# A change to a kernel

A Trainium2 kernel in Tile. Each change is traced through the code before it is run; then its result is given, and at the end why.

## The inputs

From the reference program:

~~~python
D_MODEL = 1024
BATCH = 1
SEQ = 256
DEPTH = 2
GRID_W = 64
CTX_LEN = 256
EPS = 1e-6
ROPE_BASE = 10000.0
ATTN_BLOCK = 128
A_HEADS = 4
A_DK = 128
A_DV = 128
A_WIDTH = A_HEADS * A_DK
HGRN_CHUNK = 16
B_HEADS = 4
B_HALF = 64
B_DV = 2 * B_HALF
B_WIDTH = B_HEADS * B_DV
EVEN_IN = 5 * A_WIDTH + 3 * B_WIDTH
C_HEADS = 16
C_KV_HEADS = 4
C_HEAD_DIM = 64
C_WINDOW = 128
ODD_IN = (C_HEADS + 2 * C_KV_HEADS) * C_HEAD_DIM
N_EXPERTS = 16
N_GROUPS = 4
EXPERTS_PER_GROUP = N_EXPERTS // N_GROUPS
TOP_K = 2
D_EXPERT = 1024
MOE_BLOCK = 128
N_EVEN = (DEPTH + 1) // 2
N_ODD = DEPTH // 2
F32 = jnp.float32
HEAD_DIM = 64
ATT_HEADS = D_MODEL // HEAD_DIM
ATT_WIDTH = ATT_HEADS * HEAD_DIM
ROT_DIM = HEAD_DIM // 4
ROPE_THETA = 500000.0
DILATED_PATTERNS = ((128, 1), (512, 4), (2048, 16))
MAX_REACH = 2048
Q_BLOCK = 128
SSM_WIDTH = D_MODEL // 2
SSM_GROUP = 16
SSM_GROUPS = SSM_WIDTH // SSM_GROUP
SSM_STATE = 64
POOL_WIDTH = 2 * D_MODEL
POOL_WINDOWS = (2, 4, 8, 16)
RMS_EPS = 1e-6
def setup_inputs(seed=0):
    out = dict(first_inputs(seed))
    for name, value in second_inputs(seed + 1).items():
        if name != "x":
            out[name + "_2"] = value
    return out
def setup_inputs(seed=0):
    import zlib
    import numpy as np
    out = dict(_drawn_inputs(seed))
    spreads = {}
    factors = {'hgrn_lb_logits': 8.0,
     'hgrn_onorm_g': 3.212,
     'swa_sink': 8.0,
     'ssm_a_re_2': 200.0,
     'ssm_glu_b_2': 8.0,
     'ssm_a_im_2': 33.768,
     'ssm_log_dt_2': 39.192,
     'ssm_b_re_2': 46.664,
     'ssm_b_im_2': 46.32,
     'ssm_c_re_2': 47.344,
     'ssm_c_im_2': 46.896}
    for name, (base, spread) in spreads.items():
        noise = np.random.default_rng([zlib.crc32(name.encode()), seed]).standard_normal(out[name].shape)
        drawn = base * np.exp(spread * noise) if base else spread * noise
        out[name] = __import__('jax').numpy.asarray(drawn.astype(out[name].dtype))
    for name, factor in factors.items():
        out[name] = (out[name] * factor).astype(out[name].dtype)
    return out
~~~

## The kernel

This version passes the check below. Parts that the changes do not touch are left out, as marked.

~~~python
import itertools
import math
from contextlib import ExitStack
import numpy as np
import concourse.bass as bass
import concourse.tile as tile
from concourse import mybir
from concourse._compat import with_exitstack
from concourse.bass import ds
F32 = mybir.dt.float32
F32R = mybir.dt.float32r
BF16 = mybir.dt.bfloat16
# ... lines 13 to 15 left out
OP = mybir.AluOpType
AX = mybir.AxisListType
P = 128
D = 1024
NE = 16
# ... lines 21 to 25 left out
def _consts():
# ... lines 27 to 50 left out
    cosb = np.ones((P, 256))
# ... lines 52 to 75 left out
class Kern:
    NW = 14
    NS = 3
    def __init__(self, ctx, tc, a, out, dbg=None):
        self.ctx, self.tc, self.nc, self.a, self.out, self.dbg = ctx, tc, tc.nc, a, out, dbg or {}
        nc = self.nc
        C = self.C = ctx.enter_context(tc.tile_pool(name="C", bufs=1))
        self.R = ctx.enter_context(tc.tile_pool(name="R", bufs=1))
# ... lines 84 to 91 left out
        self.K["ones"] = on
        self.ones = C.tile([P, P], F32, name="ones_f")
        nc.gpsimd.memset(self.ones, 1.0)
# ... lines 95 to 145 left out
    def wload(self, W, k0, kn, c0, cn):
        t = self.W.tile([P, 2048], F32, name="wch", tag="w")
        v = t[:, :kn * cn].rearrange("p (k c) -> p k c", k=kn)
        self.last_dma = self.nc.sync.dma_start(v, W.rearrange("(k p) c -> p k c", p=P)[:, k0:k0 + kn, c0:c0 + cn]).ins
        return v
    def split(self, v, perm=False):
# ... lines 152 to 162 left out
        else:
            self.last_h = nc.scalar.copy(h, v).ins
            self.last_l = e.tensor_tensor(l, v, h.bitcast(F32), op=OP.subtract).ins
# ... lines 166 to 179 left out
    def mm3(self, out, lh, ll, rh, rl, first, last, chk=False):
# ... lines 181 to 183 left out
        self.last_m = m(out, ll, rh, start=False, stop=last, skip_group_check=chk).ins
    def feat(self, outs, W, K, c0, x, xs, cn=512, perm=False, chk=False, it=None):
        for k, h, l in it or self.rows(W, K, c0, cn, perm):
            xh, xl = x(k)
            for i, o in enumerate(outs):
                cs = slice(i * P, (i + 1) * P)
                self.mm3(o, h[:, cs], l[:, cs], xh[:, xs], xl[:, xs], k == 0 and not (chk and i % 2), k == K - 1, chk)
    def tokm(self, outs, W, K, c0, x, ts, cn=512, chk=False):
        for k, h, l in self.rows(W, K, c0, cn):
            xh, xl = x(k)
            for i, (o, t) in enumerate(zip(outs, ts)):
                sl = slice(t * P, (t + 1) * P)
# ... lines 196 to 213 left out
    def rstd_rows(self, tiles, n, junk):
# ... lines 215 to 217 left out
        for i, x in enumerate(tiles):
            for h in range(2):
# ... lines 220 to 223 left out
                self.last_sq = nc.scalar.activation(j, src, AF.Square, accum_out=ss[:, i, h:h + 1]).ins
# ... lines 225 to 233 left out
    def row_squares(self, ss, tiles, after=None):
        for c in range(2):
            for t, x in enumerate(tiles):
                j = self.wk.tile([P, 512], F32, name="sq", tag="t2", bufs=self.t2b)
                with self.tc.issue_after(after) if after else ExitStack():
                    self.last_sq = self.nc.scalar.activation(j, x[:, c * 512:(c + 1) * 512], AF.Square, accum_out=ss[:, t, c:c + 1]).ins
# ... lines 240 to 281 left out
    def ada_group(self, layer, i, bank=False):
# ... lines 283 to 286 left out
        for k in range(8):
            w = self.wload(W, k, 1, i * 2048, 2048)
            if not bank:
                pm = ps.tile([P, 512], F32, name="pm", tag="tp", bufs=self.tpb)
            elif k == 0:
                pm = ps.tile([P, 512], F32, name="pm", tag="mm", bufs=2)
            for j in range(4):
                nc.tensor.matmul(pm[32 * j:32 * j + 32, :], self.scT[:, k, :], w[:, 0, j * 512:(j + 1) * 512],
                                 start=not bank or k == 0, stop=not bank or k == 7)
            if not bank or k == 7:
                nc.vector.tensor_tensor(M, M, pm, op=OP.add)
# ... lines 298 to 334 left out
    def ada_first(self, f):
        nc, wk, ps = self.nc, self.wk, self.ps
        W = self.a["ada_w"][0][:, :2048].rearrange("(k p) (v c) -> p k v c", p=P, v=2)
        pm = ps.tile([P, 512], F32, name="pm", tag="tp", bufs=self.tpb)
        for k in range(0, 8, 4):
# ... lines 340 to 342 left out
            for i in range(4):
                nc.tensor.matmul(pm[32 * i:32 * i + 32, :], self.scT[:, k + i, :], w[:, i].rearrange("p v c -> p (v c)"), start=k == 0, stop=k == 4)
        return pm
    def ada_first_T(self, pm, f):
        nc, wk, ps = self.nc, self.wk, self.ps
        M = wk.tile([P, 512], F32, name="M", tag="M", bufs=1)
        nc.vector.tensor_copy(M, pm)
# ... lines 350 to 356 left out
        cs = slice(2 * f, 2 * f + 2)
# ... lines 358 to 364 left out
    def norm_T(self, xs, A, B, hT, rstd, pool=False):
        dg = self.norm_rows(rstd, "dg", 1)
        for q in range(0, 8, 2):
            self.norm_evac(self.norm_turn(xs, dg, q, "tp", self.tpb), A, B, *(t[:, q:q + 2] for t in hT), q, pool)
    def norm_rows(self, rstd, tag, bufs):
        dg = self.wk.tile([P, 2, P], F32, name="dg", tag=tag, bufs=bufs)
        for i in range(2):
            self.last_dg = self.nc.vector.tensor_scalar(dg[:, i], self.ident, rstd[:, i:i + 1], None, op0=OP.mult).ins
# ... lines 373 to 379 left out
    def norm_evac(self, tp, A, B, hi, lo, q, pool):
        nc = self.nc
        t = self.wk.tile([P, 2, 256], F32, name="nt", tag="t2", bufs=self.t2b)
        for k in range(2):
            c = slice(q + k, q + k + 1)
            self.last_nt = nc.scalar.activation(t[:, k], tp[:, k].rearrange("p i c -> p (i c)"), AF.Identity, bias=B[:, c], scale=A[:, c]).ins
        nc.vector.tensor_copy(hi, t)
        e = nc.gpsimd if pool else nc.vector
        self.last_lo = e.tensor_tensor(lo, t, hi.bitcast(F32), op=OP.subtract).ins
# ... lines 389 to 393 left out
    def gain_T(self, xs, A, hT, banks, after=None):
        nc = self.nc
        for k in range(8):
# ... lines 397 to 402 left out
            with self.tc.issue_after(after) if after else ExitStack():
                self.last_nt = nc.scalar.mul(hi, src, A[:, k:k + 1]).ins
            self.last_lo = nc.vector.scalar_tensor_tensor(lo, src, A[:, k:k + 1], hi.bitcast(F32), op0=OP.mult, op1=OP.subtract).ins
    def along(self, r, tag, bufs):
# ... lines 407 to 411 left out
        nc.tensor.matmul(tp, self.ones, dg, start=True, stop=True)
# ... lines 413 to 415 left out
    def router_prep(self, layer, NT):
# ... lines 417 to 421 left out
        for r in range(nr):
# ... lines 423 to 434 left out
            nc.tensor.matmul(sp[:, r, :], self.ones, s1, start=True, stop=True)
# ... lines 436 to 438 left out
        self.NT = NT
    def router_half(self, c, lp, order):
        nc, ps, wk = self.nc, self.ps, self.wk
        cs = slice(c * 512, (c + 1) * 512)
# ... lines 443 to 445 left out
        for r in order:
            xt = wk.tile([P, 4, 256], F32, name="xrT", tag="g4", bufs=self.g4b)
            for i in range(2):
# ... lines 449 to 453 left out
                sq = nc.scalar.activation(j, X[:, cs], AF.Square, accum_out=self.rss[:, 2 * r + i, c:c + 1]).ins
                with self.tc.issue_after(sq):
                    self.last_xt = nc.scalar.copy(xt[:, :, i * P:(i + 1) * P], tp).ins
# ... lines 457 to 460 left out
    def x_gain(self):
        u = [self.W.tile([P, 2, D], F32, name="xg", tag="w") for _ in range(2)]
        self.XG = [u[t // 2][:, t % 2] for t in range(4)]
        for c in range(2):
            cs = slice(c * 512, (c + 1) * 512)
            for t in range(4):
                self.nc.gpsimd.tensor_tensor(self.XG[t][:, cs], self.X[t][:, cs], self.rows2[t // 2][:, 1, cs], op=OP.mult)
    def router_end(self, lp):
        nc, ps, wk, NT = self.nc, self.ps, self.wk, self.NT
# ... lines 470 to 476 left out
        self.rstd = self.C.tile([P, NT], F32, name="rstd", tag="rstd", bufs=1)
        nc.vector.tensor_copy(self.rstd, rs)
# ... lines 479 to 481 left out
        for r in range((NT + 1) // 2):
            l = self.lg[:, 2 * r:2 * r + 2]
            self.last_lg = nc.vector.tensor_tensor(l, l, self.SB[:, r:r + 1, :].to_broadcast([P, 2, NE]), op=OP.add).ins
        self.aff = self.C.tile([P, NT, NE], F32, name="aff", tag="aff", bufs=1)
        self.last_af = nc.scalar.activation(self.aff, self.lg, AF.Sigmoid).ins
    def layer0(self):
        nc, tc, a = self.nc, self.tc, self.a
        with ExitStack() as st:
# ... lines 490 to 511 left out
            all_ = slice(0, 512)
            self.ada_first_setup()
            for r in range(2):
                rstd = self.rstd_rows(xs[2 * r:2 * r + 2], D, [hk[1][r][:, 2 * (j // 2):2 * (j // 2) + 2, 256 * (j % 2):256 * (j % 2) + 256] for j in range(4)])
                for t in range(2):
                    nc.vector.tensor_scalar(xs[2 * r + t], xs[2 * r + t], rstd[:, t:t + 1], None, op0=OP.mult)
            def quarter(f):
                pm = self.ada_first(f)
# ... lines 520 to 527 left out
                self.ada_first_T(pm, f)
# ... lines 529 to 555 left out
            def tok_seg(c0, evac, tags="mu"):
                for f in range(2):
# ... lines 558 to 560 left out
                    for t in range(4):
                        evac(t, slice(f * 256, f * 256 + 256), o[t])
            Y = [self.R.tile([P, D], F32, name="Y", tag="big", bufs=5) for _ in range(4)]
            g = [Y[t][:, 512:] for t in range(4)]
            def ev_q(h, pm):
                s = wk.tile([P, 512], F32, name="sgq", tag="t2", bufs=self.t2b)
                nc.scalar.activation(s, pm, AF.Sigmoid)
                nc.vector.scalar_tensor_tensor(HU[h][:, 0], pm, 128 ** -0.5, s, op0=OP.mult, op1=OP.mult)
            def ev_g(t, cs, pm):
                s = wk.tile([P, 256], F32, name="sgg", tag="t2", bufs=self.t2b)
                nc.scalar.activation(s, pm, AF.Sigmoid)
                nc.vector.tensor_tensor(g[t][:, cs], pm, s, op=OP.mult)
            for h in range(4):
                ev_q(h, q0[h])
            with tc.issue_after(self.last_h), tc.issue_after(self.last_lo):
# ... lines 576 to 578 left out
            feat_seg(512, lambda h, pm: nc.scalar.activation(HU[h][:, 1], pm, AF.Sigmoid))
            v = v8(self.unit("vh"))
            tok_seg(1536, lambda t, cs, pm: nc.vector.tensor_copy(v[:, t, cs], pm))
            feat_seg(1024, lambda h, pm: nc.scalar.activation(HU[h][:, 2], pm, AF.Sigmoid))
            with tc.issue_after(self.last_h), tc.issue_after(self.last_l):
# ... lines 584 to 589 left out
            def rope_ev(dst):
                def f(h, pm):
                    nc.scalar.copy(dst[:, h], pm)
# ... lines 593 to 598 left out
            tok_seg(3584, lambda t, cs, pm: nc.scalar.copy(va[:, t, cs], pm))
# ... lines 600 to 603 left out
            for t in range(4):
                def evac(q, m, tp):
                    sl = slice(t * P, (t + 1) * P)
# ... lines 607 to 616 left out
            for c in range(2):
                cs = slice(c * 512, (c + 1) * 512)
                o = [ps.tile([P, 512], F32, name="mm", tag="mm" if c and t < 2 else "up", bufs=2 if c and t < 2 else 4) for t in range(4)]
                for k, h, l in self.rows(W2, 8, c * 512):
                    xh, xl = x(k)
                    for t in range(4):
                        ts = slice(t * P, (t + 1) * P)
# ... lines 624 to 682 left out
    def hgrn(self, HU, v, Y, S2):
# ... lines 684 to 692 left out
        for h in range(4):
            o_ps = None
            st = []
            for d in range(2):
# ... lines 697 to 704 left out
                rv = slice(None, None, -1 if d else 1)
# ... lines 706 to 758 left out
            for t in range(4):
                vt = v[:, t, h * P:(h + 1) * P]
                last = []
# ... lines 762 to 838 left out
    def route(self, NT, CB):
# ... lines 840 to 844 left out
        cmp=w.tile([P,NT*5,16],F32,name="cmp",tag="cmp",bufs=1)
        nc.gpsimd.memset(cmp,0.0)
        self_rb=self.rb.rearrange("p (g x) -> p g x",g=4)[:,None].to_broadcast([P,NT,4,4])
        with tc.issue_after(self.last_st):
            nc.vector.tensor_tensor(sel,aff.rearrange("p t (g x) -> p t g x",g=4),self_rb,op=OP.add)
        pr=w.tile([P,NT,4,6],F32,name="pr",tag="pr",bufs=1)
        nc.vector.tensor_tensor(pr[:,:,:,0:2],sel[:,:,:,0:2],sel[:,:,:,2:4],op=OP.add)
        nc.vector.tensor_tensor(pr[:,:,:,2:5],sel[:,:,:,0:3],sel[:,:,:,1:4],op=OP.add)
        nc.vector.tensor_tensor(pr[:,:,:,5:6],sel[:,:,:,0:1],sel[:,:,:,3:4],op=OP.add)
        nc.vector.tensor_reduce(sel5[:,:,4],pr,axis=AX.X,op=OP.max)
        s=sel5.rearrange("p t g x -> p (t g) x")
        for d in range(1,4):
            e=5*(3-d)+1
            nc.vector.tensor_tensor(cmp[:,:,d:d+e:5],s[:,:,:4-d],s[:,:,d:],op=OP.is_ge)
            nc.vector.tensor_tensor(cmp[:,:,4*d:4*d+e:5],s[:,:,d:],s[:,:,:4-d],op=OP.is_gt)
        wins=w.tile([P,NT,5,4],F32,name="wins",tag="wins",bufs=1)
        nc.vector.tensor_reduce(wins.rearrange("p t g x -> p (t g) x"),cmp.rearrange("p g (i j) -> p g i j",i=4),axis=AX.X,op=OP.add)
        gs=w.tile([P,NT,4],F32,name="gs",tag="gs",bufs=1)
        nc.vector.tensor_scalar(gs,wins[:,:,4],3.0,None,op0=OP.is_equal)
        oh=w.tile([P,2,NT,NE],F32,name="oh",tag="oh",bufs=1)
        for r in range(2):
            nc.vector.scalar_tensor_tensor(oh[:,r].rearrange("p t (g x) -> p t g x",g=4),wins[:,:,:4],3.0-r,gs[:,:,:,None].to_broadcast([P,NT,4,4]),
                                           op0=OP.is_equal,op1=OP.mult)
        gm=w.tile([P,NT],F32,name="gm",tag="gm",bufs=1)
        mk=w.tile([P,NT,NE],BF16,name="mk",tag="mk",bufs=1)
        nc.vector.tensor_tensor(mk,oh[:,0],oh[:,1],op=OP.add)
        tmp=w.tile([P,2,NT,NE],F32,name="tmpr",tag="tmpr",bufs=1)
        nc.vector.tensor_tensor(tmp,oh,aff[:,None].to_broadcast([P,2,NT,NE]),op=OP.mult)
        wts=w.tile([P,2,NT],F32,name="wts",tag="wts",bufs=1)
        pp=ps.tile([P,NT+1,NE],F32,name="pp",tag="tp",bufs=self.tpb)
        for t in range(NT):
            nc.tensor.matmul(pp[:,t,:],consts['tri'],mk[:,t,:],start=True,stop=(t==0))
            for u in range(t):
                nc.tensor.matmul(pp[:,t,:],consts['ones'],mk[:,u,:],start=False,stop=(u==t-1))
        for t in range(NT):
            nc.tensor.matmul(pp[:,NT,:],consts['ones'],mk[:,t,:],start=(t==0),stop=(t==NT-1))
        pos=w.tile([P,NT,NE],F32,name="pos",tag="pos",bufs=1)
        nc.vector.tensor_copy(pos,pp[:,:NT,:])
        cnt=w.tile([1,NE],I32,name="cnt",tag="cnt",bufs=1)
        nc.vector.tensor_copy(cnt,pp[:1,NT,:])
        mx=w.tile([1,1],F32,name="mx",tag="mx",bufs=1)
        nc.vector.tensor_reduce(mx,pp[:1,NT,:],axis=AX.X,op=OP.max)
        mxi=w.tile([1,1],I32,name="mxi",tag="mxi",bufs=1)
        nc.vector.tensor_copy(mxi,mx)
        pm=w.tile([P,NT,NE],F32,name="posm",tag="posm",bufs=1)
        nc.vector.scalar_tensor_tensor(pm,pos,1.0,mk,op0=OP.add,op1=OP.mult)
        nc.vector.tensor_scalar(pm,pm,-1.0,None,op0=OP.add)
        oh_=w.tile([P,NT,NE,CB],BF16,name="ohb",tag="ohb",bufs=1) if CB==64 else None
        ip=ps.tile([P,NE,5],F32,name="ip",tag="tp" if CB==128 else "U",bufs=self.tpb if CB==128 else 1)
        idx=w.tile([P,NE],I32,name="idx",tag="idx",bufs=1) if CB==128 else None
        tokf=w.tile([P,NE],F32,name="tokf",tag="tokf",bufs=1)
        wrow=w.tile([P,NE],F32,name="wrow",tag="wrow",bufs=1)
        mov=self.mov[:,:NT]
        def weights():
            nc.vector.tensor_reduce(wts,tmp,axis=AX.X,op=OP.add)
            nc.vector.tensor_tensor(gm,wts[:,0],wts[:,1],op=OP.add)
            nc.vector.reciprocal(gm,gm)
            nc.vector.tensor_tensor(wts,wts,gm[:,None].to_broadcast([P,2,NT]),op=OP.mult)
            we=w.tile([P,2,NT,NE],F32,name="we",tag="tmpr",bufs=1)
            nc.vector.tensor_tensor(we,oh,wts[:,:,:,None].to_broadcast([P,2,NT,NE]),op=OP.mult)
            v=we[:,0]
            nc.vector.tensor_tensor(v,v,we[:,1],op=OP.add)
            for i in range(3):
                nc.vector.tensor_copy(mov[:,:,:,2+i],v)
                if i<2:
                    nc.vector.tensor_tensor(v,v,mov[:,:,:,2+i],op=OP.subtract)
        def onehot(e):
            oc=[]
            for t in range(NT):
                o=oh_[:,t,e] if CB==64 else w.tile([P,P],BF16,name="ohs",tag="ohs",bufs=12)
                nc.vector.tensor_scalar(o,consts['iota'][:,:CB],pm[:,t,e:e+1],None,op0=OP.is_equal)
                oc.append(o)
            return oc
        def select(e,oc,cols):
            for t in range(NT):
                for p in range(0,P,CB):
                    nc.tensor.matmul(ip[p:p+CB,e,cols],oc[t],mov[:,t,e,cols],start=(t==0),stop=(t==NT-1))
        def tokens(es):
            nc.vector.tensor_reduce(tokf[:,es],ip[:,es,0:2],axis=AX.X,op=OP.add)
            if idx is not None:
# ... lines 925 to 931 stand in the diff
        R=dict(idx=idx,wts=wts,cnt=cnt,mxi=mxi,tokf=tokf,wrow=wrow,oh=oh_)
        def rest():
            weights()
            if CB==64:
                select(0,ones[0],slice(2,5))
                for e in ((1,4),(4,8),(8,16)):
                    others(*e)
            else:
                others(0,4)
            tm2=w.tile([P,2,NT,NE],F32,name="tmpq",tag="tmpr",bufs=1)
            nc.vector.tensor_tensor(tm2,oh,pos[:,None].to_broadcast([P,2,NT,NE]),op=OP.mult)
            pl=w.tile([P,2,NT],F32,name="pl",tag="pl",bufs=1)
            nc.vector.tensor_reduce(pl,tm2,axis=AX.X,op=OP.add)
            nc.vector.tensor_tensor(tm2,oh,consts['eid'][:,None,None,:].to_broadcast([P,2,NT,NE]),op=OP.mult)
            ex=w.tile([P,2,NT],F32,name="ex",tag="ex",bufs=1)
            nc.vector.tensor_reduce(ex,tm2,axis=AX.X,op=OP.add)
            inn=w.tile([P,2,NT],F32,name="inn",tag="inn",bufs=1)
            nc.vector.tensor_scalar(inn,pl,float(CB),None,op0=OP.is_lt)
            R.update(ex=ex,pl=pl,inn=inn)
        if CB==64:
            ones={0:onehot(0)}
            select(0,ones[0],slice(0,2))
            tokens(slice(0,1))
            ones[1]=onehot(1)
# ... lines 956 to 962 stand in the diff
        nc.vector.scalar_tensor_tensor(ng,ex,float(NE-self.NS),inn,op0=OP.is_lt,op1=OP.mult)
        ds_=w.tile([P,2,NT],F32,name="dsf",tag="dsf",bufs=1)
        nc.vector.scalar_tensor_tensor(ds_,ex,float(CB),pl,op0=OP.mult,op1=OP.add)
        zr=float((NE-self.NS)*CB)
        nc.vector.scalar_tensor_tensor(ds_,ds_,-zr,ng,op0=OP.add,op1=OP.mult)
        dest=w.tile([P,2,NT],I32,name="dest",tag="dest",bufs=1)
        nc.vector.tensor_scalar(dest,ds_,zr,None,op0=OP.add)
        R.update(dest=dest,others=others)
        return R
    def ffn(self, layer, NT, CB, rs, after, side=None):
        nc, tc, a = self.nc, self.tc, self.a
        wg, wu, wd = a["moe_w_gate"][layer], a["moe_w_up"][layer], a["moe_w_down"][layer]
        with ExitStack() as st:
            self.ps = ps = st.enter_context(tc.tile_pool(name="psM%d" % layer, bufs=1, space=bass.MemoryType.PSUM, reuse_waits="tile"))
            self.wk = wk = st.enter_context(tc.tile_pool(name="wkM%d" % layer, bufs=1, reuse_waits="tile"))
            big = CB == 128
            self.tpb = 2 if big else 1
            self.t2b = 2
            self.ygb = 4
            h2d = tc.dram_tile([NT * P, D], F32, name="h2d%d" % layer)
            xs = self.X[:NT]
            if big:
                yd = tc.dram_tile([(NE - self.NS) * CB + 1, D], F32, name="yd%d" % layer)
                self.xu = [self.unit("xu%d" % i, F32R).rearrange("p (b k c) -> p b k c", b=2, k=8) for i in range(2)]
# ... lines 987 to 1003 stand in the diff
                self.last_st = self.last_lg
                self.gs2 = (self.GT[layer, 0], self.ST[layer, 0])
                self.rb3 = wk.tile([P, NT, 3, P], BF16, name="rb3", bufs=1)
                rp = wk.tile([P, NT], BF16, name="rp", bufs=1)
                rr = wk.tile([P, NT], F32, name="rr", bufs=1)
                for i in range(3):
                    v = rr if i else self.rstd
                    for t in range(NT):
                        with tc.issue_after(self.last_af):
                            if i + t == 0:
                                tc.keep_in_program_order(nc.scalar.preload_act_table_set("silu_and_others"))
                            nc.scalar.mul(self.rb3[:, t, i], self.ones, v[:, t:t + 1])
                    if i < 2:
                        nc.gpsimd.tensor_copy(rp, v)
                        self.last_p = nc.gpsimd.tensor_tensor(rr, v, rp, op=OP.subtract).ins
            if big:
                tc.keep_in_program_order(nc.scalar.preload_act_table_set("silu_and_others"))
            R = self.route(NT, CB)
            g2 = {}
            def gates2():
                u = self.W.tile([P, 2, D], F32, name="g2", tag="w")
                for i, r in enumerate(sorted(set(rs))):
                    nc.sync.dma_start(u[:, i], self.md[layer][r, 3:4, :].to_broadcast([P, D]))
                    g2[r] = u[:, i]
            if not big:
                self.g2 = wk.tile([P, 512], F32, name="g2", bufs=1)
                for c in range(2):
                    with tc.issue_after(self.last_p):
                        nc.gpsimd.dma_start(self.g2[64 * c:64 * c + 64], self.md[layer][0, 3:4, c * 512:(c + 1) * 512].to_broadcast([64, 512]))
            def add(t, y):
                f = y[0]
                nc.gpsimd.tensor_tensor(f, f, y[1], op=OP.add)
                nc.gpsimd.tensor_tensor(f, f, g2[rs[t]], op=OP.mult)
                nc.gpsimd.tensor_tensor(xs[t], xs[t], f, op=OP.add)
            def add1(t, f):
                if big:
                    g = g2[rs[t]]
                else:
                    g = self.ou[0][:, D:]
                    if t == 0:
                        nc.sync.dma_start(g, self.md[layer][0, 3:4, :].to_broadcast([P, D]))
                nc.gpsimd.tensor_tensor(f, f, g, op=OP.mult)
                nc.vector.tensor_tensor(xs[t], xs[t], f, op=OP.add)
            def add_ps(t, c, o, n):
                cs = slice(c * 512, (c + 1) * 512)
                if big:
                    if n % 2 == 0:
                        self.fs = wk.tile([P, 2, 512], F32, name="fs", tag="s", bufs=1)
                    f = self.fs[:, n % 2]
                    nc.vector.tensor_tensor(f, o, g2[rs[t]][:, cs], op=OP.mult)
                    (nc.gpsimd if n % 2 else nc.vector).tensor_tensor(xs[t][:, cs], xs[t][:, cs], f, op=OP.add)
                    self.squares(t, c)
                else:
                    nc.vector.tensor_tensor(xs[t][:, cs], xs[t][:, cs], o, op=OP.add)
            if not big:
                nc.gpsimd.tensor_tensor(self.fpg, self.fpg, self.preg[:, 0], op=OP.mult)
            if big:
                self.nss = self.C.tile([P, 4, 2], F32, name="nss", tag="rss", bufs=1)
            over = lambda: self.overflow(NT, CB, wg, wu, wd, h2d, R, self.K, add1)
            if big:
                self.run_moe(NT, wg, wu, wd, h2d, yd, R, gates2, add, add_ps, over, after)
            else:
                self.run_small(NT, wg, wu, wd, R, add_ps, over, after, side)
# ... lines 1067 to 1079 stand in the diff
        x = (self.xu[0][:, 0], self.xu[0][:, 1])
        for q in range(0, 8, 4):
            self.split_evac(x[0][:, q:q + 4], x[1][:, q:q + 4], o[:, q:q + 4])
        return x
    def gather(self, CB, h2d, idx, e, slot=0):
        nc, w, ps, ident = self.nc, self.wk, self.ps, self.ident
        if CB == 128:
            u = self.xu[slot % 2]
            xh, xl = u[:, 0], u[:, 1]
            xg = w.tile([P, D], F32, name="xg", tag="xg", bufs=1)
            nc.gpsimd.indirect_dma_start(out=xg[:], out_offset=None, in_=h2d[:, :], in_offset=bass.IndirectOffsetOnAxis(ap=idx[:, e:e + 1], axis=0))
            for q in range(2):
                tp = ps.tile([P, 4, P], F32, name="tp", tag="tp", bufs=self.tpb)
                for c in range(4):
                    nc.tensor.transpose(tp[:, c, :], xg[:, (q * 4 + c) * P:(q * 4 + c + 1) * P], ident)
                self.split_evac(xh[:, q * 4:q * 4 + 4, :], xl[:, q * 4:q * 4 + 4, :], tp)
            return (xh, xl)
        xT = w.tile([P, 8, CB], F32, name="xT", tag="xT", bufs=2)
        xg = w.tile([P, 512], F32, name="xg", tag="s", bufs=2)
        nc.gpsimd.indirect_dma_start(out=xg[:], out_offset=None, in_=h2d.rearrange("t (h c) -> (t h) c", h=2), in_offset=bass.IndirectOffsetOnAxis(ap=idx[:, e:e + 1], axis=0))
        tp = ps.tile([P, 4, P], F32, name="tp", tag="tp", bufs=self.tpb)
        for c in range(4):
            nc.tensor.transpose(tp[:, c, :], xg[:, c * P:(c + 1) * P], ident)
        nc.vector.tensor_copy(xT.rearrange("p (h c) s -> p c h s", h=2), tp.rearrange("p c (h s) -> p c h s", h=2))
        return xT
    def mm(self, CB, out, x, load, mid=None):
        nc = self.nc
        for k0 in range(0, 8, 2):
            v = load(k0)
            if CB == 64 and not isinstance(v, list):
                v = [v[:, i] for i in range(2)]
            if mid and k0 == 4:
                mid()
            for k in range(k0, k0 + 2):
                if CB == 128:
                    h, l = self.split(v[:, k - k0:k - k0 + 1])
                    for f in range(2):
                        cs = slice(f * 512, (f + 1) * 512)
                        self.mm3(out[:, f], x[0][:, k], x[1][:, k], h[:, 0, cs], l[:, 0, cs], k == 0, k == 7)
                else:
                    for f in range(2):
                        self.last_m = nc.tensor.matmul(out[f * 64:f * 64 + 64, :], x[:, k, :], v[k - k0][:, f * 512:(f + 1) * 512],
                                                       start=(k == 0), stop=(k == 7)).ins
    def gate(self, CB, xT, lg, mid=None):
        nc, w, ps = self.nc, self.wk, self.ps
        shp = [P, 2, 512] if CB == 128 else [P, 512]
        G = ps.tile(shp, F32, name="G", tag="G", bufs=1)
        self.mm(CB, G, xT, lg, mid)
        s = w.tile(shp, F32, name="s", tag="s", bufs=1 if CB == 128 else 2)
        if CB == 128:
            for h in range(2):
                nc.scalar.activation(s[:, h], G[:, h], AF.Silu)
        else:
            self.last_s = nc.scalar.activation(s, G, AF.Silu).ins
        return s
    def up(self, CB, s, xT, lu):
        nc, ps = self.nc, self.ps
        U = ps.tile([P, 2, 512] if CB == 128 else [P, 512], F32, name="U", tag="U", bufs=1)
        self.mm(CB, U, xT, lu)
        if CB == 128:
            for h in range(2):
                nc.vector.tensor_tensor(s[:, h], s[:, h], U[:, h], op=OP.mult)
        else:
            self.last_v = nc.vector.tensor_tensor(s, s, U, op=OP.mult).ins
    def gu(self, CB, xT, lg, lu):
        s = self.gate(CB, xT, lg)
        self.up(CB, s, xT, lu)
        return s
    def hidden_T(self, CB, s):
        nc, w, ps, ident = self.nc, self.wk, self.ps, self.ident
        if CB == 128:
            hT = (self.hu[:, 0], self.hu[:, 1])
            for q in range(2):
                tp = ps.tile([P, 4, P], F32, name="tp", tag="tp", bufs=self.tpb)
                for c in range(4):
                    nc.tensor.transpose(tp[:, c, :], s[:, q, c * P:(c + 1) * P], ident)
                self.split_evac(hT[0][:, q * 4:q * 4 + 4, :], hT[1][:, q * 4:q * 4 + 4, :], tp)
        else:
            hT = w.tile([P, 8, CB], F32, name="hTe", tag="hTe", bufs=1)
            tp = ps.tile([P, 4, P], F32, name="tp", tag="tp", bufs=self.tpb)
# ... lines 1160 to 1163 left out
    def down(self, CB, s, ld, store, wr=None, hT=None):
# ... lines 1165 to 1172 left out
        if wr is not None:
            nc.vector.tensor_scalar(y[:, 0], Y[:, 0], wr, None, op0=OP.mult)
            nc.scalar.mul(y[:, 1], Y[:, 1], wr)
# ... lines 1176 to 1181 left out
    def run_moe(self, NT, wg, wu, wd, h2d, yd, R, gates2, add, add_ps, over, after):
        nc, tc, w, ps, CB = self.nc, self.tc, self.wk, self.ps, P
# ... lines 1184 to 1187 left out
        def onehot(i):
            for t in range(NT):
                f = w.tile([P, 1], F32, name="tokt", tag="tokt", bufs=2)
                nc.vector.tensor_scalar(f, R["tokf"][:, n0 + i:n0 + i + 1], -float(P * t), None, op0=OP.add)
                nc.vector.tensor_scalar(ohT[0][:, i * NT + t], self.K["iota"], f, None, op0=OP.is_equal)
        def parts(i, c, Y):
            wr = R["wrow"][:, n0 + i:n0 + i + 1]
            nc.scalar.mul(ys[i][:, c], Y[:, c], wr)
            nc.vector.scalar_tensor_tensor(ys[i][:, 2 + c], Y[:, c], wr, ys[i][:, c].bitcast(F32), op0=OP.mult, op1=OP.subtract)
        def sums(c, first, last):
            for i in range(0, NT, 2):
# ... lines 1199 to 1201 left out
                for q in range(first, last):
# ... lines 1203 to 1206 left out
                if last == self.NS:
# ... lines 1208 to 1210 left out
        xT = R["x0"]
# ... lines 1212 to 1215 left out
        for e in range(NE - 1):
            xn = self.gather(CB, h2d, R["idx"], e + 1, e + 1)
            self.up(CB, s, xT, ld(wu[e]))
            if 4 + 3 * e < NE:
                with tc.issue_after(self.last_l), tc.issue_after(self.last_m):
# ... lines 1221 to 1230 left out
            else:
# ... lines 1232 to 1240 left out
                onehot(e - n0)
# ... lines 1242 to 1246 left out
        onehot(self.NS - 1)
# ... lines 1248 to 1253 left out
        for c in range(2):
            cs = slice(c * 512, (c + 1) * 512)
# ... lines 1256 to 1265 left out
    def run_small(self, NT, wg, wu, wd, R, add_ps, over, after, side=None):
        nc, w, ps, CB = self.nc, self.wk, self.ps, 64
        ld = lambda W: (lambda k: self.pre.pop(0) if self.pre else self.wload(W, k, 2, 0, D))
        acc = [[ps.tile([P, 512], F32, name="acc", tag="acc", bufs=2 * NT) for _ in range(2)] for _ in range(NT)]
        def rows(e):
# ... lines 1271 to 1283 left out
            gain, shift = (v[:, :, None].to_broadcast([P, 8, CB]) for v in self.gs2)
            nc.vector.tensor_tensor(xT, tp, rc[:, None, :].to_broadcast([P, 8, CB]), op=OP.mult)
            nc.vector.tensor_tensor(xT, xT, gain, op=OP.mult)
            self.last_v = nc.vector.tensor_tensor(xT, xT, shift, op=OP.add).ins
            return xT
        def sums(e, Y):
# ... lines 1290 to 1299 left out
            def f():
                for c in range(2):
                    for t in range(NT):
                        r = slice(64 * c, 64 * c + 64)
# ... lines 1304 to 1316 left out
        with self.tc.issue_after(first):
# ... lines 1318 to 1352 left out
    def side_step(self, side):
        with self.tc.issue_after(self.last_v), self.tc.issue_after(self.last_p):
            return next(side, True) is None
    def overflow(self, NT, CB, wg, wu, wd, h2d, R, consts, add):
        nc,w,tc=self.nc,self.wk,self.tc
        CO=NT*P-CB; nb=CO//CB
        with ExitStack() as late:
            for i in self.late:
                late.enter_context(tc.issue_after(i))
            mreg=nc.values_load(R['mxi'][:1,0:1],min_val=0,max_val=NT*P)
        with tc.If(mreg>CB):
# ... lines 1364 to 1368 left out
            if CB==64:
                for t in range(NT):
# ... lines 1371 to 1373 left out
                    nc.vector.tensor_scalar(h,h,self.rstd[:,t:t+1],None,op0=OP.mult)
# ... lines 1375 to 1450 left out
    def x_parts(self, c):
        nc = self.nc
        cs = slice(c * 512, (c + 1) * 512)
# ... lines 1454 to 1460 left out
    def layer1(self):
        nc, tc, a = self.nc, self.tc, self.a
        with ExitStack() as st:
# ... lines 1464 to 1469 left out
            rstd = self.rstd_of(self.nss, 4)
            for r in (1, 0):
                self.norm_T(self.X[2 * r:2 * r + 2], self.AT[1, r], self.BT[1, r], hT[r], rstd[:, 2 * r:2 * r + 2])
# ... lines 1473 to 1484 left out
            behind = tc.issue_after(self.last_dg)
            behind.__enter__()
            for k, h, l in self.rows(W, 8, 1024):
                f, e = k == 0, k == 7
                for r in (1, 0):
                    xh, xl = hT[r][0][:, k], hT[r][1][:, k]
                    for i in range(2):
                        cs = slice(i * P, (i + 1) * P)
                        self.mm3(up[i][:, 256 * r:256 * r + 256], h[:, cs], l[:, cs], xh, xl, f and r == 1, e, True)
                    for t in range(2):
                        ts = slice(t * P, (t + 1) * P)
# ... lines 1496 to 1503 left out
            def queries(s):
                b = [ps.tile([P, 2, 256], F32, name="qb", tag="mm", bufs=2) for _ in range(2)]
                self.feat([b[i // 2][:, i % 2] for i in range(4)], W, 8, s * 512, lambda k: (hT[0][0][:, k], hT[0][1][:, k]),
                          slice(0, 256), perm=True, chk=True)
# ... lines 1508 to 1513 left out
            def attend(s, t, beside={}):
# ... lines 1515 to 1554 left out
                sl = slice(t * P, (t + 1) * P)
# ... lines 1556 to 1558 left out
            def out_weights(c, q):
                cs = slice(c * 512, (c + 1) * 512)
# ... lines 1561 to 1565 left out
            def out_half(c, q, ws=None):
                if q == 0:
                    o[:] = [ps.tile([P, 512], F32, name="mm", tag="up", bufs=4) for _ in range(2)]
                for k0, (h, l) in zip(range(0, 4, 2), ws or out_weights(c, q)):
                    for k in range(2):
                        j = 4 * q + k0 + k
                        for t in range(2):
                            ts = slice(t * P, (t + 1) * P)
# ... lines 1574 to 1582 left out
            for c in range(2):
                cs = slice(c * 512, (c + 1) * 512)
                if c:
                    out_half(c, 0)
                    lp = ps.tile([P, 512], F32, name="lp", tag="mm", bufs=2)
                    with tc.issue_after(self.last_h):
# ... lines 1589 to 1600 left out
            with tc.issue_after(self.last_xt):
# ... lines 1602 to 1659 left out
    def ssm_prep(self):
# ... lines 1661 to 1723 left out
        for c in range(2):
            nc.gpsimd.memset(Bx[c], 0.0)
            for g in range(2):
                pp = slice(64 * g, 64 * g + 64)
# ... lines 1728 to 1739 left out
        for c, nm in enumerate(("ssm_c_re_2", "ssm_c_im_2")):
# ... lines 1741 to 1748 left out
            if c == 0:
                nc.scalar.copy(self.LC[0][:, 0], tp)
                nc.scalar.mul(self.LC[0][:, 1], tp, -1.0)
            else:
                nc.scalar.mul(self.LC[1][:, 0], tp, -1.0)
# ... lines 1754 to 1760 left out
        for k in range(8):
            n = 2 ** k
            for q in range(4):
                i0 = 16 * k + 4 * q
                C = c1[:, i0:i0 + 4, None].to_broadcast([P, 4, n])
# ... lines 1766 to 1778 left out
    def post(self, o, g, out=None):
        nc, wk = self.nc, self.wk
        for t in range(2):
            ss = self.C.tile([P, 4, 2], F32, name="ss", tag="ss", bufs=2)[:, :1]
            ys = []
            for c in range(2):
                j = wk.tile([P, 512], F32, name="sq", tag="t2", bufs=self.t2b)
                self.last_sq = nc.scalar.activation(j, o[2 * t + c], AF.Square, accum_out=ss[:, 0, c:c + 1]).ins
# ... lines 1787 to 1790 left out
            for c in range(2):
                cs = slice(c * 512, (c + 1) * 512)
# ... lines 1793 to 1796 left out
    def out_proj(self, o, W, k0, n, K, m, first, last):
        for i0 in range(k0, k0 + n, 2):
            w = self.wload(W, i0, 2, 0, D)
            hl = [self.split(w[:, i:i + 1]) for i in range(2)]
            end = last and i0 + 2 == k0 + n
            for k, t in [(k, t) for t in range(2) for k in range(2)] if end else [(k, t) for k in range(2) for t in range(2)]:
                h, l = hl[k]
                mh, ml = m(i0 + k)
                ts = slice(t * P, (t + 1) * P)
                for c in range(2):
                    cs = slice(c * 512, (c + 1) * 512)
                    self.mm3(o[2 * t + c], mh[:, ts], ml[:, ts], h[:, 0, cs], l[:, 0, cs], first and i0 + k == k0, end and k == 1)
    def proj2(self, x, W, K, c0, tag, bufs, it=None):
        b = [self.ps.tile([P, 2, 256], F32, name="pj", tag=tag, bufs=bufs) for _ in range(2)]
        self.feat([b[i // 2][:, i % 2] for i in range(4)], W, K, c0, x, slice(0, 256), chk=True, it=it)
# ... lines 1812 to 1822 left out
    def even2(self):
        nc, tc, a = self.nc, self.tc, self.a
        with ExitStack() as st:
# ... lines 1826 to 1840 left out
            for c in range(2):
                cs = slice(c * 512, (c + 1) * 512)
                for t in range(2):
                    j = wk.tile([P, 512], F32, name="sqg", tag="t2", bufs=self.t2b)
                    with tc.issue_after(self.last_lo):
                        nc.vector.tensor_tensor(j, xs[t][:, cs], self.gains[:, 0, cs], op=OP.mult)
                    with tc.issue_after(self.last_sq):
# ... lines 1848 to 1857 left out
            with tc.issue_after(self.last_l):
# ... lines 1859 to 1879 left out
            for s in range(2):
# ... lines 1881 to 1888 left out
                for t in range(2):
                    nc.scalar.mul(v[:, t, s * 512:(s + 1) * 512], o[t], rf[:, 2 + t:3 + t])
# ... lines 1891 to 1900 left out
    def dil_pair(self, j, qT, kT, v, ga, dil, ma):
# ... lines 1902 to 1904 left out
        for t in range(2):
            o, n = cols[t]
            for m in range(2):
                r = slice(64 * m, 64 * m + 64)
# ... lines 1909 to 1948 left out
    def ssm(self, uT, gs, mh):
# ... lines 1950 to 1958 left out
        for q in range(4):
            yp = ps.tile([P, 256], F32, name="yps", tag="yp", bufs=1)
            zs = []
            for j in range(4):
                i = 4 * q + j
                r = slice(32 * j, 32 * j + 32)
# ... lines 1965 to 1983 left out
            for n, (lc, k, c) in enumerate(((0, 0, 0), (1, 1, 1), (2, 1, 0), (2, 0, 1))):
                for j in range(4):
                    r = slice(32 * j, 32 * j + 32)
# ... lines 1987 to 1990 left out
        for c in range(4):
            pm = ps.tile([P, 256], F32, name="gl", tag="bu", bufs=2)
            for k in range(4):
                nc.tensor.matmul(pm, gw[:, k, c * P:(c + 1) * P], yT[:, k], start=(k == 0), stop=(k == 3))
            s = wk.tile([P, 256], F32, name="sy", tag="rot", bufs=2)
            nc.scalar.activation(s, pm, AF.Sigmoid, bias=gb[:, c:c + 1])
# ... lines 1997 to 1999 left out
    def odd2(self):
        nc, tc, a = self.nc, self.tc, self.a
        with ExitStack() as st:
# ... lines 2003 to 2011 left out
            with tc.issue_after(self.last_sq):
# ... lines 2013 to 2107 left out
~~~

## The check

Each version is built for the chip and then run in the instruction-level simulator with its race detector on. The run must end, and the outputs must be finite and agree with the reference within bounds. A version can fail by a data race, a semaphore race, a deadlock, NaN or inf, wrong values, a read of memory that it has not written, or a refusal by the build. The simulator fills memory that was never written with NaN and refuses most reads of bytes that still belong to an earlier tile. Tile gives a tile its slot at its first write; tiles of one tag take their slots in the order in which the code first writes them, while other ready work may be reordered; a deadlock over slots is found when the kernel is built.

## Change 1, to the kernel above

~~~diff
--- before.py
+++ after.py
@@ -925,7 +925,7 @@
                 nc.vector.tensor_copy(idx[:,es],tokf[:,es])
         def others(e0,e1):
             for e in range(e0,e1):
-                select(e,ones.get(e) or onehot(e),slice(0,5))
+                select(e,ones.get(e) or onehot(e),slice(2 if CB==128 and e==1 else 0,5))
             tokens(slice(e0,e1))
             es=slice(0 if e0==1 else e0,e1)
             nc.vector.tensor_reduce(wrow[:,es],ip[:,es,2:5],axis=AX.X,op=OP.add)
@@ -956,7 +956,11 @@
             R['rest']=rest
             return R
         ones={}
-        R['x0']=self.first_x(NT,pm)
+        def second():
+            ones[1]=onehot(1)
+            select(1,ones[1],slice(0,2))
+            tokens(slice(1,2))
+        R['x0']=self.first_x(NT,pm,second)
         rest()
         ex,pl,inn=R['ex'],R['pl'],R['inn']
         ng=w.tile([P,2,NT],F32,name="ng",tag="ng",bufs=1)
@@ -987,17 +991,13 @@
                 self.hu = wk.tile([P, 2, 8, P], F32R, name="hu", bufs=1)
             if big:
                 shift = lambda t: self.rows2[t // 2][:, 0]
+                self.last_st = self.last_lg
                 for t in range(NT):
                     h = self.XG[t]
-                    if t == 0:
-                        with tc.issue_after(self.last_lg):
-                            self.last_st = nc.vector.scalar_tensor_tensor(h, h, self.rstd[:, :1], shift(0), op0=OP.mult, op1=OP.add).ins
-                    else:
-                        with tc.issue_after(self.last_af) if t > 1 else ExitStack():
-                            last = nc.scalar.mul(h, h, self.rstd[:, t:t + 1]).ins
+                    with tc.issue_after(self.last_af) if t > 1 else ExitStack():
+                        last = nc.scalar.mul(h, h, self.rstd[:, t:t + 1]).ins
                 for t in range(NT):
-                    if t:
-                        nc.gpsimd.tensor_tensor(self.XG[t], self.XG[t], shift(t), op=OP.add)
+                    nc.gpsimd.tensor_tensor(self.XG[t], self.XG[t], shift(t), op=OP.add)
                     with tc.issue_after(last):
                         nc.scalar.dma_start(h2d[t * P:(t + 1) * P, :], self.XG[t])
             else:
@@ -1067,13 +1067,15 @@
     def preload(self, layer, n):
         W = [self.a["moe_w_" + s][layer][0] for s in ("gate", "up")]
         self.pre = [self.wload(W[i // 4], 2 * (i % 4), 2, 0, D) for i in range(n)]
-    def first_x(self, NT, pm):
+    def first_x(self, NT, pm, second):
         nc = self.nc
         oc = [self.hu[:, 0, t] for t in range(NT)]
         for t in range(NT):
             nc.vector.tensor_scalar(oc[t], self.K["iota"], pm[:, t, :1], None, op0=OP.is_equal)
         o = self.ps.tile([P, 8, P], F32, name="x0", tag="U", bufs=1)
         for t in range(NT):
+            if t == 2:
+                second()
             for c in range(8):
                 nc.tensor.matmul(o[:, c], self.XG[t][:, c * P:(c + 1) * P], oc[t].bitcast(F32), start=t == 0 and c % 4 == 0,
                                  stop=t == NT - 1, skip_group_check=True)
~~~

### Trace

1. The hunks, in order.
 - `others`: for CB==128 and e==1, `select` covers columns 2:5 of `ip` instead of 0:5. It touches PSUM tile `ip` (tag "tp") and `mov`.
 - `route`: a new closure `second` fills `ones[1]` (tag "ohs", 12 slots), selects columns 0:2 of expert 1 and calls `tokens(slice(1,2))`, which writes `tokf` and `idx`. It is passed to `first_x`.
 - `ffn`: the DVE multiply-add for `XG[0]` is gone. `XG[0]` now takes `nc.scalar.mul` and a gpsimd add, as t=1..3 do. `self.last_st` becomes `self.last_lg`.
 - `first_x`: takes `second` and calls it at t == 2, inside the accumulation loop over `o` (tag "U").

2. Are the names in `second` bound when it runs? `onehot`, `select` and `tokens` are nested functions of `route` printed above. `ones={}` is assigned just before `second`, and `others` reads the same local. The CB==64 branch has its own `ones={0:onehot(0)}` and returns before `first_x`. Its slice stays 0:5 because of `CB==128 and`. The printed call passes three arguments to match the new signature.

3. Are all columns of `ip` still written before they are read? `ip` is [P,16,5] fp32, 320 bytes per partition, inside one 2 KiB bank.
 - In `second`, t=0..3 write `ip[:,1,0:2]`, with start at t=0 and stop at t=3. `tokens` then reads exactly those two columns.
 - In `rest`, `others(0,4)` runs e=0 with 0:5, e=1 with 2:5, and e=2 and e=3 with 0:5. `tokens(slice(0,4))` reads `ip[:,0:4,0:2]`, where e=1's pair comes from `second`. `wrow` reads 2:5 of e=0..3, all written here.
 - The pages of later experts go through `ones.get(e)`, which is None for e≥4, so they keep 0:5.

4. Does a start flag destroy expert 1's pair? `select(0,…,0:5)` starts at t=0 and clears bits over the bank. The Trainium skill's PSUM page states that only the bits are cleared: bytes that the matmul does not write keep their data and stay readable by VectorE. No later matmul without a start names `ip[:,1,0:2]`: the 2:5 group of e=1 starts anew and writes three other columns. Each group in `ip` runs t=0..3 to its end, on a dependent chain, before the next begins, so no open partial sum is cut either. The pair survives with its finished sum.

5. Does the interleaving break `o`? `o` is [P,8,128] fp32, 4096 bytes, two banks. At t=0, c=0 and c=4 start, one per bank; c=1..3 and 5..7 find clear bits and overwrite. t=1 accumulates. Then `second` issues four matmuls whose output is `ip`, a different live PSUM tile and so another bank. Their start clears only that bank, per the same page. t=2 and t=3 accumulate into `o` with its bits set. The group is left open across foreign matmuls, but these lie outside its zero region.

6. Does `mov[:,t,1,0:2]` hold data by then? `weights()` writes only `mov[:,:,:,2+i]`, and it runs in `rest`, after `second`. Columns 0:2 are written in lines left out. Among the printed lines from `first_x` to the old read in `others` nothing writes them, and `select(0,ones[0],slice(0,2))` on the CB==64 path reads them before `weights()`. So the token columns do not hang on `weights()`. Columns 2:5 of expert 1 are still read after `weights()` in `rest`.

7. Slots of "ohs". `onehot(1)` takes four, `onehot(0)` four, `onehot(2)` four: 12 of 12. `onehot(3)` needs four back. The first to come back are expert 0's; their last reader is `select(0,…,0:5)`, which is traced before `onehot(3)`, and needs `weights()`, a DVE chain without an "ohs" tile. The readers can run without `onehot(3)`, so no circle of waits. In the release order nothing later reads `ones[1]`, since `others` is not called for e=1 again in the printed `run_moe` lines, whose condition begins at `4 + 3 * e`.

8. Slots of "tp", two of them. `pp` is written first, then `ip`; earlier `ip`'s first write came in `rest`, now in `first_x`. `first_x` allocates only "U", so the order pp, ip is unchanged. `second` needs no third "tp" slot. `gather` takes the other slot after `pp`'s readers, all of which are DVE reads (`pos`, `cnt`, `mx`) traced earlier. `o` needs no more than its own "U" buffer.

9. Can the second `tokens` race with a reader of `idx`? `tokens(slice(1,2))` writes `idx[:,1:2]`, then `tokens(slice(0,4))` writes `idx[:,0:4]`, with the same values. `gather` of expert 1 is traced in `run_moe`, after `route`, so it depends on the second write. The early copy saves little there, but values agree. Both writes are on DVE and Tile tracks them. The DVE read of `ip` against the PE writes of `select(0)` in the same bank is a same-tile pair of two engines, which Tile serializes.

10. Now the `XG` hunk. For t=0: `nc.scalar.mul(h, h, self.rstd[:, 0:1])`, then a gpsimd add of `shift(0)` = `rows2[0][:,0]`, then the DMA on the scalar queue behind `last`. The removed instruction carried the computation and an edge after `last_lg`. The new multiply depends on `self.rstd`, and on `x_gain`'s write of `XG[0]`, by data. The value is still h·rstd + shift, rounded once more; the router's own logits do not read `XG`. All gpsimd operands are SBUF tiles, the same kind that t=1 uses (`rows2[0]` is the very one).

11. Is `last_st` still right for its reader? `with tc.issue_after(self.last_st)` wraps a DVE `tensor_tensor` into `sel`. `last_lg` is an `nc.vector.tensor_tensor(...).ins`, so the edge stays on DVE, and the instruction precedes this one in tracing. The `sel` operand `aff` still orders it behind the sigmoid. Scalar edges: muls t=2,3 follow `last_af`; `last` is mul t=3; the four DMAs follow it. `last_af` needs the logits only, none of these muls, so the edges form no cycle. The order of DMA t=0 after the gpsimd add is a data dependency, not an edge that was removed.

12. Do `first_x` readers of `XG[0]` get the final value? The matmul at t=0 reads after the gpsimd add in program order, so Tile gives it a wait. At t=0 that wait may be longer, a matter of time.

13. Weighing: the riskiest new access is the read of `ip[:,1,0:2]` by `tokens(slice(0,4))` after other starts in that bank. It closes because `slice(2 if CB==128 and e==1 else 0,5)` leaves the pair untouched and a start clears bits, not data. Left-out writers of `mov` are the remaining uncertainty. The forecast is that the version passes.

Verdict before the run: it passes the check (chance of passing: 88 in 100).

### Result

The version passed the check.

## Why change 1 passed

A near version read memory that it had not written, or went out of bounds:

~~~text
RuntimeError: Attempt to read data for sbuf tensor mov_561 (id: 96) accessed memory that's partially uninitialized
~~~

From that version to this one:

~~~diff
--- before.py
+++ after.py
@@ -926,6 +926,5 @@
         def others(e0,e1):
             for e in range(e0,e1):
-                if CB==64 or e!=1:
-                    select(e,ones.get(e) or onehot(e),slice(0,5))
+                select(e,ones.get(e) or onehot(e),slice(2 if CB==128 and e==1 else 0,5))
             tokens(slice(e0,e1))
             es=slice(0 if e0==1 else e0,e1)
@@ -960,5 +959,5 @@
         def second():
             ones[1]=onehot(1)
-            select(1,ones[1],slice(0,5))
+            select(1,ones[1],slice(0,2))
             tokens(slice(1,2))
         R['x0']=self.first_x(NT,pm,second)
~~~

The place most likely to break is the early `select` for expert 1, which runs inside `first_x`, before `rest()` calls `weights()`. In `mov`, columns 2 to 4 are written by `nc.vector.tensor_copy(mov[:,:,:,2+i],v)` in `weights()`.

The near version called `select(1,ones[1],slice(0,5))` in `second`, so its matmul's moving operand took in those three columns before any write. Its message names `mov_561` as "partially uninitialized", which fits columns 0:2 being filled and 2:5 not. That columns 0:2 are filled is confirmed by this version's pass; their writer is in lines left out.

This version keeps `select(1,ones[1],slice(0,2))` early, and `others(0,4)`, called after `weights()`, adds `slice(2 if CB==128 and e==1 else 0,5)`. So 2:5 is read only once written, and `ip[:,1,0:2]` keeps the pair from `second`. Later starts in that bank clear has_written bits, not data, by the PSUM skill page, and no later matmul names those two columns. The deciding rule, that a matmul's read of unwritten bytes in its moving operand is refused, comes from the message.

On a chip. No chip run of this version is shown, and a pass in the simulator leaves that open.

The trace in hindsight. Step 6 decided it: it separated columns 0:2 from 2:5 of `mov` and placed `weights()` after `second`. It rested partly on left-out lines for the writer of 0:2; the result settles that doubt. Steps 3 and 4 close the survival of `ip[:,1,0:2]`.

Step 2's "returns before `first_x`" holds: the call `R['x0']=self.first_x(NT,pm,second)` stands after that branch's `return R`. Step 3 gives a wrong reason for the later experts: they keep 0:5 because `e==1` is false for them, not because `ones.get(e)` is None. Step 10's "rounded once more" is not settled by code: the removed `scalar_tensor_tensor` also did a multiply, then an add. Step 7's claim about later `run_moe` calls rests partly on left-out lines; the recount of 12 slots holds.

To carry over. When a matmul group is moved ahead of part of its operand's preparation, check column by column which writer has already run, and that a later start in the same PSUM bank leaves the finished columns unnamed.
